# A change to a kernel

A Trainium2 kernel in raw Bass. Each change is traced through the code before it is run; then its result is given, and at the end why.

## The inputs

From the reference program:

~~~python
D_MODEL = 1024
BATCH = 1
SEQ = 512
DEPTH = 2
HEAD_DIM = 64
D_MIX = D_MODEL
DN_HEADS = 6
DN_WIDTH = DN_HEADS * HEAD_DIM
FX_HEADS = 6
FX_WIDTH = FX_HEADS * HEAD_DIM
POOL_GROUPS = 4
POOL_WIDTH = D_MIX - DN_WIDTH - FX_WIDTH
POOL_GROUP_DIM = POOL_WIDTH // POOL_GROUPS
POOL_WINDOWS = (2, 4, 8, 16)
CONV_WIDTH = 4
DN_CHUNK = 64
FX_BLOCK = 128
D_FF = 2816
N_EXPERTS = 8
TOP_K = 2
D_FF_EXPERT = 1536
N_DENSE = (DEPTH + 1) // 2
N_MOE = DEPTH // 2
EPS = 1e-6
N_IN = 4 * DN_WIDTH + 2 * DN_HEADS + 3 * FX_WIDTH + FX_HEADS + POOL_WIDTH
F32 = jnp.float32
DEPTH_2 = 1
CHUNK = 64
N_MEM = 256
A_HEADS = 8
A_HEAD_DIM = 64
A_WIDTH = A_HEADS * A_HEAD_DIM
DECAY_LORA = 64
AAA_LORA = 64
GATE_LORA = 128
LNX_EPS = 64e-5
B_BLOCKS = 8
B_WIDTH = 512
B_BLOCK_DIM = B_WIDTH // B_BLOCKS
B_CONV = 4
LRU_C = 8.0
X_HEADS = 4
X_HEAD_DIM = D_MODEL // X_HEADS
FFN_CONV = 3
NORM_EPS = 1e-6
RWKV_COLS = 3 * A_WIDTH + DECAY_LORA + AAA_LORA + GATE_LORA
_drawn_inputs = setup_inputs
def setup_inputs(seed=0):
    out = dict(first_inputs(seed))
    for name, value in second_inputs(seed + 1).items():
        if name != "x":
            out[name + "_2"] = value
    return out
def setup_inputs(seed=0):
    import zlib
    import numpy as np
    out = dict(_drawn_inputs(seed))
    spreads = {}
    factors = {'fx_qnorm': 3.849,
     'fx_knorm': 3.444,
     'b_in_2': 2.725,
     'k_k_2': 8.0,
     'k_a_2': 3.254,
     'lnx_g_2': 4.09,
     'lnx_b_2': 8.0,
     'conv_b_b_2': 3.892,
     'b_rg_a_2': 8.0,
     'b_rg_x_2': 8.0,
     'norm_x_g_2': 8.0,
     'norm_mem_g_2': 7.849,
     'ffn_conv_b_2': 33.618,
     'norm_ffn_g_2': 8.0}
    for name, (base, spread) in spreads.items():
        noise = np.random.default_rng([zlib.crc32(name.encode()), seed]).standard_normal(out[name].shape)
        drawn = base * np.exp(spread * noise) if base else spread * noise
        out[name] = __import__('jax').numpy.asarray(drawn.astype(out[name].dtype))
    for name, factor in factors.items():
        out[name] = (out[name] * factor).astype(out[name].dtype)
    return out
~~~

## The kernel

This version passes the check below. Parts that the changes do not touch are left out, as marked.

~~~python
import math
from contextlib import ExitStack
import concourse.bass as bass
from concourse import mybir
F32 = mybir.dt.float32
F32R = mybir.dt.float32r
ALU = mybir.AluOpType
ACT = mybir.ActivationFunctionType
AX = mybir.AxisListType
P = 128
T = 512
D = 1024
DT = D // P
TT = T // P
HD = 64
CH = 64
NCH = T // CH
# ... lines 18 to 30 left out
def turn_identity(m, pe, out, n):
    for _ in range(n):
        pe.transpose(out, m.ident[:, :], m.ident[:, :])
# ... lines 34 to 42 left out
    def sem(self, name):
        s = self.m.free_sems.pop() if self.m.free_sems else self.nc.alloc_semaphore(f"{name}_{self.what}_{len(self.sems)}")
        self.sems.append(s)
        return s
# ... lines 47 to 89 left out
def setup_phase(m, persist):
# ... lines 91 to 94 left out
    m.early = Early(m, EARLY_AT)
# ... lines 96 to 101 left out
    m.act_hi = persist.sb("act_hi", [P, DT, T], F32R)
    m.lo_at = -(-nc.sbuf_base // 32) * 32
    m.act_lo = persist.sb("act_lo", [P, DT, T], F32R)
    m.eps = persist.sb("eps", [P, 1])
    mask_buffers(m, persist)
    with Phase(m, "setup") as ph:
        stage = ph.sb("stage", [P, stages, P])
        xs = ph.sb("xs", [P, TT, D])
        ps = ph.banks()
# ... lines 111 to 115 left out
        for names, src, n, width, twice in rows:
            for v, name in enumerate(names):
                m.columns[name] = at + v * n
            done = 0
# ... lines 120 to 147 left out
        jobs = [(m.xT[:, k, :], k, T) for k in range(DT)] + [(m.params[:, s * P:(s + 1) * P], s, P) for s in range(stages)]
# ... lines 149 to 162 left out
        def _(dve):
            for n in range(0, len(jobs), 2):
                dst, bank, w = jobs[n]
# ... lines 166 to 168 left out
        def _(act):
# ... lines 170 to 172 left out
            for n in range(1, len(jobs), 2):
                dst, bank, w = jobs[n]
                act.wait_ge(turned, n + 1)
                act.activation(dst, ps[:, bank, 0:w], ACT.Copy).then_inc(copied_odd, 1)
# ... lines 177 to 179 left out
class Deferred:
    def __init__(self, m, ph, ps, x, gain, hi, lo, n=T, full=None, rstd=None, keep=None):
        self.m, self.x, self.gain, self.hi, self.lo, self.n = m, x, gain, hi, lo, n
        self.known = rstd is not None
        self.rstd = rstd if self.known else keep if keep is not None else ph.sb("rstd", [P, n])
        self.hi_done, self.done = ph.sem("x_rounded"), ph.sem("x_split")
        if not self.known:
            self.sq = full if full is not None else ph.sb("sq", [P, DT, n])
            self.sums = ps[:, 0, 0:n]
            self.squared, self.added, self.added_high, self.added_all, self.summed, self.root = (
                ph.sem(s) for s in ("squared", "added", "added_high", "added_all", "summed", "root"))
    def ready(self, t):
        return t + 1
# ... lines 193 to 200 stand in the diff
            for k in range(DT):
                act.activation(self.sq[:, k, :], self.x[:, k, :], ACT.Square).then_inc(self.squared, 1)
    def root_of_sums(self, act):
        if not self.known:
# ... lines 205 to 217 left out
            dve.wait_ge(self.added, DT // 2 - 1)
            dve.wait_ge(self.added_high, DT // 2 - 1)
            dve.tensor_tensor(self.sq[:, 0, :], self.sq[:, 0, :], self.sq[:, DT // 2, :], ALU.add).then_inc(self.added_all, 1)
    def sum_up(self, pe):
# ... lines 222 to 229 stand in the diff
    def rest_tiles(self, dve):
        if not self.known:
            high = DT // 2
            for n, k in enumerate(range(high + 1, DT)):
# ... lines 234 to 236 left out
                dve.tensor_tensor(self.sq[:, high, :], self.sq[:, high, :], self.sq[:, k, :], ALU.add).then_inc(self.added_high, 1)
    def root_ready(self, dve):
        if not self.known:
            dve.wait_ge(self.root, 2)
class Split:
    late = ()
    def __init__(self, ph, tiles, hi, lo):
        self.tiles, self.hi, self.lo = tiles, hi, lo
# ... lines 245 to 255 stand in the diff
        pass
    def rest_tiles(self, dve):
        pass
    def root_of_sums(self, act):
        pass
    def add_up(self, pool):
        pass
    def add_all(self, dve):
        pass
    def sum_up(self, pe):
        pass
    def root_ready(self, dve):
# ... lines 268 to 280 stand in the diff
            act.activation(self.hi[:, t, :], self.z[:, t, :], ACT.Copy).then_inc(self.rounded, 1)
    def rest_tiles(self, dve):
        dve.wait_ge(self.rooted, 1)
        for t in self.late:
            dve.tensor_tensor(self.z[:, t, :], self.z[:, t, :], self.logs[:, t, :], ALU.mult).then_inc(self.scaled, 1)
        for t in self.late:
            dve.wait_ge(self.rounded, t + 1)
            dve.tensor_tensor(self.lo[:, t, :], self.z[:, t, :], self.hi[:, t, :].bitcast(F32), ALU.subtract).then_inc(self.done, 1)
def norm_of(m, gain, hi=None, lo=None, full=None, rstd=None, keep=None):
    return lambda ph, ps: Deferred(m, ph, ps, m.xT, gain, m.act_hi if hi is None else hi, m.act_lo if lo is None else lo,
                                   full=full, rstd=rstd, keep=keep)
# ... lines 292 to 296 left out
class Early:
    def __init__(self, m, at):
        self.tile = m.nc.alloc_sbuf_tensor_at("early", [P, EARLY], F32, offset=at)
        self.landed, self.sent = m.nc.alloc_semaphore("early_landed"), 0
    def load(self, sp, sources):
        kt, width, at = sources[0].shape[1], sum(src.shape[2] for src in sources), 0
# ... lines 303 to 306 left out
    def view(self, kt, width):
        return self.tile[:, 0:kt * width].rearrange("p (k n) -> p k n", k=kt)
class Job:
    def __init__(self, groups, nf, load, hi, lo, dve, act=None, kt=DT, n=T, loads=(1, 1), after=None, tiles_a_group=1):
        self.groups, self.nf, self.load, self.hi, self.lo = groups, nf, load, hi, lo
        self.dve, self.act, self.kt, self.n, self.loads = dve, act, kt, n, loads
        self.after, self.tiles_a_group = after, tiles_a_group
        self.taken, self.base, self.begin, self.needs, self.by_rows = None, None, None, None, False
        self.heads = halves_of(nf)[0]
# ... lines 316 to 318 left out
    def view(self, buffer, q):
        if self.by_rows:
            size = self.heads * self.nf * P
            return buffer[:, q * size:(q + 1) * size].rearrange("p (k n) -> p k n", k=self.heads)
        tiles = self.half(q)
        return buffer[:, self.kt * P * tiles.start:self.kt * P * tiles.stop].rearrange("p (k n) -> p k n", k=self.kt)
# ... lines 325 to 340 left out
def dense_phase(m, make_jobs, what="dense", first=None, then=None, slot_size=SLOT):
    nc = m.nc
    with Phase(m, what) as ph:
        raw = [ph.sb(f"raw{s}", [P, slot_size]) for s in range(2)]
        w_hi = [ph.sb(f"w_hi{s}", [P, slot_size], F32R) for s in range(2)]
        w_lo = [ph.sb(f"w_lo{s}", [P, slot_size], F32R) for s in range(2)]
        ps = ph.banks()
# ... lines 348 to 353 stand in the diff
        early_landed = m.early.sent
        block = ph.enter_context(nc.Block())
        group0, land0 = [], []
        g = 0
        at = [[0, 0], [0, 0]]
        for job in jobs:
            group0.append(g)
            land0.append([list(x) for x in at])
# ... lines 362 to 371 left out
        def bank(j, k):
            return 4 * ((group0[j] + k) % 2)
        def is_early(j, i, k):
            return j == 0 and k == 0 and isinstance(i, int) and i == 0
        def raw_view(j, i, k, q):
            if q == 0 and is_early(j, i, k):
# ... lines 378 to 383 stand in the diff
                def body(i, k, j=j, job=job):
                    slot, unit, _ = place(j, i, k)
                    sp.wait_ge(split, unit * 2 + 2)
                    sources = job.load(i * 2 + k)
                    assert len(sources) == sum(job.loads)
                    for q in range(2):
                        first = 0
                        if q == 0 and is_early(j, i, k):
                            sp.nop().then_inc(landed[slot][q], 16)
                            continue
                        for src in sources[:job.loads[0]] if q == 0 else sources[job.loads[0]:]:
                            width = src.shape[2]
                            sp.dma_start(job.view(raw[slot], q)[:, :, first:first + width], src).then_inc(landed[slot][q], 16)
                            first += width
                over_groups(sp, job.groups, body, peel=j == 0 or job.begin is not None, middle=job.begin)
            if then:
                sp.wait_ge(split, 5)
                m.early.load(sp, then)
        if first:
            @block.gpsimd
            def _(pool):
                first.add_up(pool)
# ... lines 406 to 414 stand in the diff
            for j, job in enumerate(jobs):
                looped = (job.groups - 1) // 2
                peeled = bool(first) and j == 0 and looped > 0
                def pair(i, j=j, begins=False):
                    split_group(j, i, 1)
                    if begins:
                        after_second(eng)
                        if extra:
                            extra(eng, 0, -1)
                        split_group(j, i + 1, 0)
                        at_first(eng)
                    if extra and isinstance(i, int):
                        extra(eng, j, 2 * i)
                    empty(j, i, 0)
                    if not begins:
                        split_group(j, i + 1, 0)
                    if extra and isinstance(i, int):
                        extra(eng, j, 2 * i + 1)
                    empty(j, i, 1)
                if peeled:
                    pair(0, begins=True)
                if looped - peeled > 1:
                    with eng.Fori(int(peeled), looped) as i:
                        pair(i)
                elif looped - peeled:
                    pair(int(peeled))
                for g in range(2 * looped, job.groups):
                    if g + 1 < job.groups:
                        split_group(j, (g + 1) // 2, (g + 1) % 2)
                    elif j + 1 < len(jobs):
                        split_group(j + 1, 0, 0)
                    if first and j == 0 and g == 0:
                        after_second(eng)
                        at_first(eng)
                    if extra:
                        extra(eng, j, g)
                    empty(j, g // 2, g % 2)
        @block.scalar
        def _(act):
            def round_unit(j, i, k, halves=(0, 1)):
                slot, unit, land = place(j, i, k)
                act.wait_ge(full, unit + 1)
                for q in halves:
                    if q == 0 and is_early(j, i, k):
                        act.wait_ge(m.early.landed, early_landed)
                    act.wait_ge(landed[slot][q], land[q])
                    act.activation(jobs[j].view(w_hi[slot], q), raw_view(j, i, k, q), ACT.Copy).then_inc(rounded, 1)
            def empty(j, i, k):
# ... lines 463 to 469 stand in the diff
            dve.nop().then_inc(split, 4)
            dve.nop().then_inc(taken, 2)
            def rest_unit(j, i, k, halves=(0, 1)):
                slot, unit, _ = place(j, i, k)
                for q in halves:
                    dve.wait_ge(rounded, unit * 2 + (q + 1))
                    dve.tensor_tensor(jobs[j].view(w_lo[slot], q), raw_view(j, i, k, q), jobs[j].view(w_hi[slot], q).bitcast(F32),
                                      ALU.subtract).then_inc(split, 1)
            def empty(j, i, k):
# ... lines 479 to 489 stand in the diff
                    if aside and j == 0 and begins:
                        aside.tensor(pe, 0, 0, -1)
                    pe.wait_ge(taken, i * 2 + (group0[j] + k + 1))
                    slot, unit, _ = place(j, i, k)
                    for f in range(2 if job.by_rows else 0):
                        out = ps[:, bank(j, k) + f, 0:job.nf * P]
                        for t in range(job.kt):
                            q, at = t // job.heads, t % job.heads
                            if f == 0 and at == 0:
                                pe.wait_ge(split, unit * 2 + (q + 5))
                            hi, lo = (job.view(w[slot], q)[:, at, :] for w in (w_hi, w_lo))
                            x_hi, x_lo = (x[:, t, f * P:(f + 1) * P] for x in (job.hi, job.lo))
                            pe.matmul(out, x_hi, lo, start=t == 0, stop=False)
                            pe.matmul(out, x_lo, hi, start=False, stop=False)
                            last = pe.matmul(out, x_hi, hi, start=False, stop=t == job.kt - 1)
# ... lines 505 to 513 stand in the diff
                        out = ps[:, bank(j, k) + f, 0:job.n]
                        for t in tiles:
                            x_hi, x_lo = job.hi[:, t, :], job.lo[:, t, :]
                            if begins and f == 0:
                                if j == 0 and first and (not late or t in late):
                                    pe.wait_ge(first.done, first.ready(t))
                                if job.after is not None and t % job.tiles_a_group == 0:
                                    pe.wait_ge(taken, 2 + group0[job.after] + t // job.tiles_a_group + 1)
                            at = f - job.half(q).start
                            cols = slice(at * P, (at + 1) * P)
                            begin, end = t == passes[0][0], t == passes[-1][-1]
# ... lines 525 to 568 left out
def ffn_phase(m, then):
    gate, up, down = m.ins["ffn_gate"][0], m.ins["ffn_up"][0], m.ins["ffn_down"][0]
    half = 11
    def jobs(ph, ps, norm):
        buffers, jobs = swiglu_buffers(ph, half), []
# ... lines 574 to 581 left out
    m.before = persist.sb("before", [P, CH])
# ... lines 583 to 603 left out
    def keep(view, base, pattern, mult, op=ALU.is_ge, fill=0.0):
# ... lines 605 to 629 left out
def chunk_phase(m, r):
    nc = m.nc
    H, pairs = r.heads, r.heads // 2
    L = 6
    with Phase(m, "chunk") as ph:
# ... lines 635 to 637 left out
        ps = ph.banks()
# ... lines 639 to 676 left out
        def _(pe):
# ... lines 678 to 755 left out
            order = [(l, p) for l in range(1, L) for p in range(pairs)]
# ... lines 757 to 831 left out
        ps = ph.banks()
# ... lines 833 to 887 left out
def read_phase(m, r, then):
    nc = m.nc
    pairs = r.heads // 2
    with Phase(m, "read") as ph:
        ps = ph.banks()
        begun, full, kept = ph.sem("begun"), ph.sem("full"), ph.sem("kept")
# ... lines 894 to 931 left out
def turn_part(m, ph, ps, pairs, n=T, banks=8):
    nt = n // P
    tiles = [(src, dst, tile) for src, dst, k in pairs for tile in range(k)]
    turned, kept = ph.sem("turned"), ph.sem("kept")
    def tensor(pe):
        for k, (src, _, tile) in enumerate(tiles):
            if k >= banks:
                pe.wait_ge(kept, k - banks + 1)
            for t in range(nt):
                last = pe.transpose(ps[:, k % banks, t * P:(t + 1) * P], src[:, tile, t * P:(t + 1) * P], m.ident[:, :])
            last.then_inc(turned, 1)
# ... lines 943 to 958 left out
def plain_job(m, w, first, groups, nf, dst, hi=None, lo=None, **more):
    def load(g):
        return two_loads(k_major(w), g * (nf * P) + first, nf)
    def dve(eng, g, b, n):
        size = more.get("n", T)
        view, norm = more["ps"][:, b:b + nf, 0:size], more.get("norm")
# ... lines 965 to 967 left out
    return Job(groups, nf, load, hi if hi is not None else m.act_hi, lo if lo is not None else m.act_lo, dve, n=more.get("n", T))
def add_job(m, w, ps, nf=2):
# ... lines 970 to 978 left out
HALF = DT // 2
COLS = 3 * P
def woven_phase(m, what, make_groups, first, make_aside):
    nc = m.nc
    with Phase(m, what) as ph:
        raw = [m.early.view(HALF, COLS)] + [ph.sb(f"raw{s}", [P, HALF, COLS]) for s in range(1, 3)]
        w_hi = [ph.sb(f"w_hi{s}", [P, HALF, COLS], F32R) for s in range(2)]
        w_lo = [ph.sb(f"w_lo{s}", [P, HALF, COLS], F32R) for s in range(2)]
# ... lines 987 to 993 stand in the diff
        halves = [(g, k) for g in range(len(groups)) for k in range(2)]
        N = len(halves)
        bank = lambda g: 4 * (g % 2)
        early_landed = m.early.sent
        landed_by, total = [], [0, 0, 0]
        for h, (g, _) in enumerate(halves):
            total[h % 3] += 16 * len(groups[g].sources) if h else 0
            landed_by.append(total[h % 3])
        @block.sync
        def _(sp):
            aside.sync(sp)
            for h, (g, k) in enumerate(halves):
                if h == 0:
                    continue
                if h >= 3:
                    sp.wait_ge(split, h - 2)
                at = 0
                for src in groups[g].sources:
                    width = src.shape[2]
                    sp.dma_start(raw[h % 3][:, :, at:at + width], src[:, k * HALF:(k + 1) * HALF, :]).then_inc(landed[h % 3], 16)
                    at += width
                assert at == COLS
        @block.gpsimd
        def _(pool):
            norm.add_up(pool)
            aside.gpsimd(pool)
        @block.scalar
# ... lines 1021 to 1035 stand in the diff
                round_half(h + 2)
                if h == 0:
                    norm.root_of_sums(act)
                aside.scalar(act, h)
        @block.vector
        def _(dve):
            def rest_half(h):
                if h < N:
# ... lines 1044 to 1051 stand in the diff
            for h in range(N):
                rest_half(h + 2)
                g, k = halves[h]
                if g == 0 and k:
                    norm.root_ready(dve)
                if k:
                    dve.wait_ge(full, h + 1)
                    aside.start(dve, g)
                    groups[g].evict(dve, bank(g)).then_inc(taken, 1)
# ... lines 1061 to 1069 stand in the diff
                    for t in range(HALF):
                        x = k * HALF + t
                        if g == 0 and f == 0:
                            pe.wait_ge(norm.done, norm.ready(x))
                        hi, lo = (w[h % 2][:, t, f * P:(f + 1) * P] for w in (w_hi, w_lo))
                        pe.matmul(out, lo, m.act_hi[:, x, :], start=x == 0, stop=False)
                        pe.matmul(out, hi, m.act_lo[:, x, :], start=False, stop=False)
                        last = pe.matmul(out, hi, m.act_hi[:, x, :], start=False, stop=x == DT - 1)
                    if f == 2:
                        last.then_inc(full, 1)
# ... lines 1080 to 1083 left out
def dn_aside(m, ph, ps, taken, l, mix, s, r, fx):
# ... lines 1085 to 1092 left out
    small, late = fab[:, 1:4], fab[:, 3]
# ... lines 1094 to 1098 left out
        ph.sem(n) for n in ("tap", "conv", "silu", "squared", "summed", "logged", "rooted", "normed"))
    (fsquared, fsummed, flogged, frooted, fnormed) = (
        ph.sem(n) for n in ("fsquared", "fsummed", "flogged", "frooted", "fnormed"))
    g_act, g_dve, rows_done, spread, made, turned, kept = (
        ph.sem(n) for n in ("g_act", "g_dve", "rows_done", "spread", "made", "turned", "kept"))
    f_act, f_dve, gated = (ph.sem(n) for n in ("f_act", "f_dve", "gated"))
    masks_done = ph.sem("masks_done") if l == 0 else None
    consts, landed, pooled, p_full, p_kept = (ph.sem(n) for n in ("consts", "landed", "pooled", "p_full", "p_kept"))
# ... lines 1107 to 1158 left out
    def keep(act, n, dst, p, bank=7):
# ... lines 1160 to 1360 left out
    def turn(pe, src, p, bank=7):
# ... lines 1362 to 1431 left out
def forget_attention_part(m, ph, ps, r, fx, masked):
# ... lines 1433 to 1437 left out
        ph.sem(s) for s in ("v_turned", "v_kept", "even_copied", "even_own", "odd_own", "odd_keys"))
    scored, causal, topped, exped, inverse, normed, turned, kept, out_full, out_kept = (
        ph.sem(s) for s in ("scored", "causal", "topped", "exped", "inverse", "normed", "turned", "kept", "out_full", "out_kept"))
    low, high = slice(0, HD), slice(HD, P)
# ... lines 1442 to 1501 left out
    def tensor(pe, n):
        if n == -1:
            for p in range(3):
                if p >= 2:
                    pe.wait_ge(v_kept, p - 1)
                for t in range(TT):
                    last = pe.transpose(ps[:, 4 + p % 2, t * P:(t + 1) * P], v[:, p, t * P:(t + 1) * P], m.ident[:, :])
                last.then_inc(v_turned, 1)
        if n == 0:
            pe.wait_ge(v_kept, 3)
        if 0 <= n < PIECES:
            scores(pe, n)
        if 0 <= n - LAG < PIECES:
            turn_back(pe, n - LAG)
        if n >= LAG + TT and (n - LAG) % TT == 0:
            out_of(pe, (n - LAG) // TT - 1)
# ... lines 1518 to 1571 left out
def dn_core_phase(m, layer, r, fx, ready, then):
    nc = m.nc
    pairs, L = 3, 6
    with Phase(m, "core") as ph:
# ... lines 1576 to 1579 left out
        ps = ph.banks()
# ... lines 1581 to 1589 left out
        weighed, squared, summed, logged, rounded, split = (
# ... lines 1591 to 1609 left out
        order = [(l, p) for l in range(1, L) for p in range(pairs)]
# ... lines 1611 to 1907 left out
def mixer(m, l, then, route=None):
    w = m.ins["w_in"][l]
    with Phase(m, "mix") as mix:
# ... lines 1911 to 1917 left out
        r.heads, r.decayed = 6, True
# ... lines 1919 to 1922 left out
        with Phase(m, "dn") as s:
# ... lines 1924 to 1931 left out
            r.last = s.sb("last", [P, 3, NCH])
            def groups(ph, ps, norm):
                def trio(first, dst):
                    def evict(dve, b):
                        view = ps[:, b:b + 3, :]
# ... lines 1937 to 1969 left out
class Route:
    EARLY = 6
    GAIN = "norm2_1"
    def __init__(self, m):
        self.m = m
        self.h = m.nc.alloc_sbuf_tensor_at("route_h", [P, DT, T], F32, offset=ROUTE_AT)
        self.hi = m.nc.alloc_sbuf_tensor_at("route_hi", [P, DT, T], F32R, offset=ROUTE_AT + DT * T * 4)
        self.ring = m.nc.alloc_sbuf_tensor_at("route_sq", [P, 3, T], F32, offset=ROUTE_AT + 2 * DT * T * 4)
        self.squared, self.added, self.weighted, self.rounded, self.split = (
            m.nc.alloc_semaphore(f"route_{n}") for n in ("squared", "added", "weighted", "rounded", "split"))
    def place_rest(self, at):
        self.end = at + self.EARLY * T * 4
# ... lines 1982 to 2020 left out
def route_phase(m, route, x_tok, x_rows, place, lists, table, slots, spare, piece):
    nc = m.nc
    E, N = EXPERTS, ITEM_COLS
    assert ITEMS <= N
    with Phase(m, "route") as ph:
# ... lines 2026 to 2028 left out
        w_hi, w_lo = ph.sb("w_hi", [P, DT, E], F32R), ph.sb("w_lo", [P, DT, E], F32R)
# ... lines 2030 to 2040 left out
        tiles, more, begin, end = (ph.sb(n, [P, 1]) for n in ("tiles", "more", "begin", "end"))
        mine, shift, before = (ph.sb(n, [P, N]) for n in ("mine", "shift", "before"))
        RUN, PROB, NTH, ONE = (slice(32 * q, 32 * q + E) for q in range(4))
        DEEP = 3 * 32 + E
        ps = ph.banks()
        (consts, filled, parts, summed, root, full, by_expert_done, logits_full, centred, exped, turned, kept, stored) = (
            ph.sem(n) for n in ("consts", "filled", "parts", "summed", "root", "full", "by_expert_done", "logits_full", "centred", "exped",
                                "turned", "kept", "stored"))
# ... lines 2049 to 2052 left out
        RING = 5
# ... lines 2054 to 2139 left out
            pe.wait_ge(v_done, STEPS["tiles"])
# ... lines 2141 to 2211 left out
            assert n == STEPS["tiles"]
# ... lines 2213 to 2233 left out
def experts_phase(m, x_rows, y_rows, place, lists, table, slots, spare, piece, then):
    nc = m.nc
    PAIRS = 3
    A, B = 2 * PAIRS, 4
    U = A + B
    RING = 5
    assert 2 * U % RING == 0
    SLOT_A, SLOT_B = DT * BANK, 6 * BANK
# ... lines 2242 to 2248 left out
        raw = [ph.sb(f"raw{s}", [P, SLOT_A // 2]) for s in range(RING)]
        w_hi = [ph.sb(f"w_hi{s}", [P, SLOT_A], F32R) for s in range(2)]
        w_lo = [ph.sb(f"w_lo{s}", [P, SLOT_A], F32R) for s in range(2)]
# ... lines 2252 to 2261 left out
        ps = ph.banks()
        landed = [ph.sem(f"landed{s}") for s in range(RING)]
        (rounded, split, used, raw_used, picked, listed, list_kept, rows_asked, xg_turned, xg_rounded, xg_done, weighed, way_step, way_made,
         silu_done, h_done, h_turned, ht_rounded, ht_done, ho_done, y_kept_first, y_kept_second, y_asked, y_free, all_sent, tile_turned, tile_added) = (
            ph.sem(s) for s in ("rounded", "split", "used", "raw_used", "picked", "listed", "list_kept", "rows_asked", "xg_turned", "xg_rounded",
                                "xg_done", "weighed", "way_step", "way_made", "silu_done", "h_done", "h_turned", "ht_rounded", "ht_done", "ho_done",
                                "y_kept_first", "y_kept_second", "y_asked", "y_free", "all_sent", "tile_turned", "tile_added"))
# ... lines 2269 to 2352 left out
            def round_half(i, v, q):
                n = halves(v)
                ring = (2 * v + q) % RING
                act.wait_ge(landed[ring], landed_by(i, 2 * v + q))
                if q == 0:
                    act.wait_ge(used, i * U + (v + 1))
                s = slice(q * n, (q + 1) * n)
                act.activation(w_hi[v % 2][:, s], raw[ring][:, 0:n], ACT.Copy).then_inc(rounded, 1)
# ... lines 2361 to 2394 left out
            def rest_half(i, v, q):
                n = halves(v)
                s = slice(q * n, (q + 1) * n)
                dve.wait_ge(rounded, i * (2 * U) + (2 * v + q + 1))
                dve.tensor_tensor(w_lo[v % 2][:, s], raw[(2 * v + q) % RING][:, 0:n], w_hi[v % 2][:, s].bitcast(F32),
                                  ALU.subtract).then_inc(split, 1)
# ... lines 2401 to 2584 left out
class SideTiles:
    def __init__(self, m, gain, rstd, weights, rows, at):
        place = lambda name, shape, offset: m.nc.alloc_sbuf_tensor_at(m.name(name), shape, F32, offset=offset)
        self.m, self.gain, self.rstd, self.weights, self.rows = m, gain, rstd, weights, rows
        low, high = (place(f"side_h{q}", [P, DT // 2, T], (m.hi_at, m.lo_at)[q]) for q in range(2))
# ... lines 2590 to 2593 left out
        self.landed, self.stored = ([m.nc.alloc_semaphore(f"{n}{q}") for q in range(2)] for n in ("side_landed", "side_stored"))
        self.weighted, self.full, self.kept, self.scaled = (
            m.nc.alloc_semaphore(n) for n in ("side_weighted", "side_full", "side_kept", "side_scaled"))
# ... lines 2597 to 2606 left out
    def tensor(self, pe, ps, n, steps=range(DT)):
        for k in steps:
            if n == 0:
                pe.wait_ge(self.weighted, k + 1)
            if k == 0:
                pe.wait_ge(self.landed[n % 2], 16 * (n // 2 + 1))
                if n >= 2:
                    pe.wait_ge(self.kept, n - 1)
            last = pe.matmul(ps[:, 6 + n % 2, :], self.w[n % 2][:, k, :], self.h[k], start=k == 0, stop=k == DT - 1)
            if k == DT - 1:
                last.then_inc(self.full, 1)
# ... lines 2618 to 2622 left out
    def scale(self, pool, n):
        pool.wait_ge(self.kept, n + 1)
        pool.tensor_tensor(self.stage[n % 2][:, :], self.stage[n % 2][:, :], self.rstd[:, :], ALU.mult).then_inc(self.scaled, 1)
# ... lines 2626 to 2631 left out
    gelu, out, landed, conv, lam_a, lam_v, full, sig, v_done, a_done = (
        ph.sem(s) for s in ("gelu", "out", "landed", "conv", "lam_a", "lam_v", "full", "sig", "v_done", "a_done"))
# ... lines 2634 to 2637 left out
    bank = lambda n: n % 6
    def tensor(pe, n):
        j = n % N
        if n == 0:
            pe.wait_ge(landed, 32)
        pe.wait_ge(conv, 4 * (j + 1))
        if n >= 6:
            pe.wait_ge(sig, n - 5)
        w = wx if n >= N else wa
        pe.matmul(ps[0:HD, bank(n), :], w[0:HD, j, :], xb[0:HD, j, :], start=True, stop=True).then_inc(full, 1)
        pe.wait_ge(full, 2 * n + 1)
        pe.matmul(ps[HD:P, bank(n), :], w[HD:P, j, :], xb[HD:P, j, :], start=True, stop=True).then_inc(full, 1)
# ... lines 2650 to 2739 left out
        ps = ph.banks()
# ... lines 2741 to 2782 left out
        self.landed = m.nc.alloc_semaphore("lora_landed")
# ... lines 2784 to 2791 left out
        wa, wg, landed = lora.wa, lora.wg, lora.landed
        ps = ph.banks()
        full, kept, scaled = (ph.sem(s) for s in ("full", "kept", "scaled"))
# ... lines 2795 to 2827 left out
        ps = ph.banks()
# ... lines 2829 to 2893 left out
    scanned, before, a_done, v_done = (ph.sem(s) for s in ("scanned", "before", "a_done", "v_done"))
# ... lines 2895 to 2928 left out
        ps = ph.banks()
        scale = rw_scale_part(m, ph, rw, ld, kk, b, bd, kd, r.last)
        turned, kept = ph.sem("turned"), ph.sem("kept")
        block = ph.enter_context(m.nc.Block())
        tiles = [(v, r.v_tok, j, 0) for j in range(N)] + [(kk, r.a_tok, j, 3) for j in range(N)]
# ... lines 2934 to 2966 left out
ASIDE_BANKS = (2, 3, 6, 7)
# ... lines 2968 to 2970 left out
    (summed, centred, squared, logged, rooted, normed, shifted, gated, rounded, lo_done, weighed, eps_done) = (
        ph.sem(f"out_{s}") for s in ("summed", "centred", "squared", "logged", "rooted", "normed", "shifted", "gated", "rounded",
                                     "lo_done", "weighed", "eps_done"))
    mem_landed, mem_squared, mem_logged, mem_rooted, mem_scaled, mem_turned, mem_rounded, mem_done = (
        ph.sem(f"mem_{s}") for s in ("landed", "squared", "logged", "rooted", "scaled", "turned", "rounded", "done"))
    bank = lambda j: ps[:, ASIDE_BANKS[j], :]
# ... lines 2977 to 2984 left out
    def tensor(pe, job, group, f):
        if (job, group, f) == (0, 0, -1):
            for j in range(N):
                pe.matmul(bank(j), m.pair_ones[:, :], y[:, j, :], start=True, stop=True).then_inc(summed, 1)
        if (job, group, f) == (0, 0, 1):
            for j in range(N):
                pe.wait_ge(squared, j + 1)
                pe.matmul(bank(j), m.pair_ones[:, :], sq[:, j, :], start=True, stop=True).then_inc(summed, 1)
        if (job, group, f) == (3, 1, 1):
            for k in range(DT):
                for t in range(2):
                    if k == 0:
                        pe.wait_ge(mem_scaled, t + 1)
                    last = pe.transpose(mem_bank(k)[:, t * P:(t + 1) * P], rows[:, t, k * P:(k + 1) * P], m.ident[:, :])
                if k % 2:
                    last.then_inc(mem_turned, 1)
# ... lines 3001 to 3063 left out
    part.load_memory, part.lo_done, part.tiles = load_memory, lo_done, N
# ... lines 3065 to 3070 left out
        view = ps[:, b:b + nf, :]
# ... lines 3072 to 3078 left out
    job = Job(groups, nf, load, m.act_hi, m.act_lo, dve, act)
# ... lines 3080 to 3118 left out
            r.last = s.sb("last", [P, 4, NCH])
# ... lines 3120 to 3211 left out
        ps = ph.banks()
# ... lines 3213 to 3311 left out
    job = Job(D // (NF * P), NF, load, x_hi, x_lo, dve)
# ... lines 3313 to 3368 left out
class LastNorm:
    def __init__(self, m, gain):
# ... lines 3371 to 3373 left out
        self.squared, self.weighted, self.added = (m.nc.alloc_semaphore(f"last_{n}") for n in ("squared", "weighted", "added"))
# ... lines 3375 to 3482 left out
~~~

## The check

Each version is built for the chip and then run in the instruction-level simulator with its race detector on. The run must end, and the outputs must be finite and agree with the reference within bounds. A version can fail by a data race, a semaphore race, a deadlock, NaN or inf, wrong values, a read of memory that it has not written, or a refusal by the build. The simulator fills memory that was never written with NaN and refuses most reads of bytes that still belong to an earlier tile.

## Change 1, to the kernel above

~~~diff
--- before.py
+++ after.py
@@ -193,8 +193,14 @@
     late = ()
     def times(self, ap, nf):
         return self.rstd[:, :].unsqueeze(1).to_broadcast([P, nf, self.n])
-    def roots(self, act):
+    order = tuple(range(DT))
+    weights_before = {1: 0, 2: 1}
+    def rounded_tile(self, pe, t):
+        pe.wait_ge(self.hi_done, t + 1)
+    def roots(self, act, weights):
         for k in range(DT):
+            if k in self.weights_before:
+                weights(act, self.weights_before[k])
             act.activation(self.hi[:, k, :], self.x[:, k, :], ACT.Copy, scale=col(self.m, self.gain, k)).then_inc(self.hi_done, 1)
     def round_tiles(self, act):
         if not self.known:
@@ -222,8 +228,10 @@
         if not self.known:
             pe.wait_ge(self.added_all, 1)
             pe.matmul(self.sums, self.m.ones[:, :], self.sq[:, 0, :], start=True, stop=True).then_inc(self.summed, 1)
-    def scale(self, dve):
+    def scale(self, dve, weights):
         for k in range(DT):
+            if k in self.weights_before:
+                weights(dve, self.weights_before[k])
             dve.wait_ge(self.hi_done, k + 1)
             dve.scalar_tensor_tensor(out=self.lo[:, k, :], in0=self.x[:, k, :], scalar=col(self.m, self.gain, k),
                                      in1=self.hi[:, k, :].bitcast(F32), op0=ALU.mult, op1=ALU.subtract).then_inc(self.done, 1)
@@ -245,11 +253,19 @@
         self.rounded, self.done = ph.sem("y_rounded"), ph.sem("y_done")
     def ready(self, t):
         return t + 1
-    def roots(self, act):
+    order = tuple(range(DT))
+    weights_before = {1: 0, 2: 1}
+    def rounded_tile(self, pe, t):
+        pe.wait_ge(self.rounded, t + 1)
+    def roots(self, act, weights):
         for t, y in enumerate(self.tiles):
+            if t in self.weights_before:
+                weights(act, self.weights_before[t])
             act.activation(self.hi[:, t, :], y, ACT.Copy).then_inc(self.rounded, 1)
-    def scale(self, dve):
+    def scale(self, dve, weights):
         for t, y in enumerate(self.tiles):
+            if t in self.weights_before:
+                weights(dve, self.weights_before[t])
             dve.wait_ge(self.rounded, t + 1)
             dve.tensor_tensor(self.lo[:, t, :], y, self.hi[:, t, :].bitcast(F32), ALU.subtract).then_inc(self.done, 1)
     def round_tiles(self, act):
@@ -268,13 +284,17 @@
         pass
 class LateSplit(Split):
     late = (0, 1, 2)
+    order = (4, 5, 6, 7, 3)
     def __init__(self, ph, z, logs, hi, lo):
         self.z, self.logs, self.hi, self.lo = z, logs, hi, lo
         self.rooted, self.scaled, self.rounded, self.done = (ph.sem(f"z_{n}") for n in ("rooted", "scaled", "rounded", "done"))
-    def roots(self, act):
+    def roots(self, act, weights):
+        weights(act, 0)
+        weights(act, 1)
         act.activation(self.logs, self.logs, ACT.Exp, scale=-0.5).then_inc(self.rooted, 1)
-    def scale(self, dve):
-        pass
+    def scale(self, dve, weights):
+        weights(dve, 0)
+        weights(dve, 1)
     def round_tiles(self, act):
         for t in self.late:
             act.wait_ge(self.scaled, t + 1)
@@ -348,6 +368,8 @@
         landed = [[ph.sem(f"landed{s}{q}") for q in range(2)] for s in range(2)]
         first = first and first(ph, ps[:, 7:8])
         rounded, split, full, taken = (ph.sem(s) for s in ("rounded", "split", "full", "taken"))
+        if first:
+            part_rounded, part_split = ph.sem("part_rounded"), ph.sem("part_split")
         jobs = make_jobs(ph, ps, first)
         jobs, aside = jobs if isinstance(jobs, tuple) else (jobs, None)
         assert all(job.kt * job.nf * P <= slot_size for job in jobs)
@@ -378,6 +400,12 @@
                 return m.early.view(jobs[0].kt, jobs[0].heads * P)
             return jobs[j].view(raw[(group0[j] + k) % 2], q)
         assert jobs[0].loads[0] == 1
+        half_kt = jobs[0].kt // 2
+        parts = [range(0, half_kt), range(half_kt, jobs[0].kt)]
+        if first:
+            parts = parts if first.order[0] in parts[0] else parts[::-1]
+        def part_of(view, n):
+            return view[:, parts[n].start:parts[n].stop, :]
         @block.sync
         def _(sp):
             for j, job in enumerate(jobs):
@@ -406,9 +434,10 @@
                 if aside:
                     aside.gpsimd(pool)
         def walk(eng, split_group, empty, before, then, at_first, after_second, extra):
-            split_group(0, 0, 0, (0,))
             if first:
                 before(eng)
+            else:
+                split_group(0, 0, 0, (0,))
             split_group(0, 0, 0, (1,))
             if first:
                 then(eng)
@@ -463,7 +492,15 @@
                 if jobs[j].act:
                     act.wait_ge(full, i * 2 + (group0[j] + k + 3))
                     jobs[j].act(act, i * 2 + k, bank(j, k), i * 2 + (k + 1))
-            walk(act, round_unit, empty, first and first.roots, first and first.round_tiles, first and first.root_of_sums,
+            def round_part(act, n):
+                if n == 0:
+                    act.wait_ge(m.early.landed, early_landed)
+                act.activation(part_of(jobs[0].view(w_hi[0], 0), n), part_of(raw_view(0, 0, 0, 0), n), ACT.Copy
+                               ).then_inc(rounded if n else part_rounded, 1)
+            def opening(act):
+                act.wait_ge(full, 1)
+                first.roots(act, round_part)
+            walk(act, round_unit, empty, opening, first and first.round_tiles, first and first.root_of_sums,
                  lambda act: None, aside and aside.scalar)
         @block.vector
         def _(dve):
@@ -479,11 +516,62 @@
                 dve.wait_ge(full, i * 2 + (group0[j] + k + 3))
                 dve.wait_ge(taken, i * 2 + (group0[j] + k + 2))
                 jobs[j].dve(dve, i * 2 + k, bank(j, k), i * 2 + (k + 1)).then_inc(taken, 1)
-            walk(dve, rest_unit, empty, first and first.scale, first and first.rest_tiles, first and first.root_ready,
+            def rest_part(dve, n):
+                dve.wait_ge(rounded if n else part_rounded, 1)
+                dve.tensor_tensor(part_of(jobs[0].view(w_lo[0], 0), n), part_of(raw_view(0, 0, 0, 0), n),
+                                  part_of(jobs[0].view(w_hi[0], 0), n).bitcast(F32), ALU.subtract).then_inc(split if n else part_split, 1)
+            def opening(dve):
+                first.scale(dve, rest_part)
+            walk(dve, rest_unit, empty, opening, first and first.rest_tiles, first and first.root_ready,
                  first and first.add_all, aside and aside.vector)
         @block.tensor
         def _(pe):
+            def open_tile(out, job, order):
+                hi, lo = job.view(w_hi[0], 0), job.view(w_lo[0], 0)
+                def product(w, x, t, begin=False, end=False):
+                    return pe.matmul(out, w[:, t, 0:P], x[:, t, :], start=begin, stop=end)
+                def high(n):
+                    t = order[n]
+                    pe.wait_ge(part_rounded if t in parts[0] else rounded, 1)
+                    if t not in first.late and not first.late:
+                        first.rounded_tile(pe, t)
+                    product(hi, job.hi, t, begin=n == 0)
+                def low_weight(n):
+                    t = order[n]
+                    if t in parts[0]:
+                        pe.wait_ge(part_split, 1)
+                    else:
+                        pe.wait_ge(split, 5)
+                    return product(lo, job.hi, t)
+                def low_tile(n):
+                    t = order[n]
+                    if not first.late:
+                        pe.wait_ge(first.done, first.ready(t))
+                    return product(hi, job.lo, t, end=n == len(order) - 1 and not first.late)
+                high(0)
+                if first.late:
+                    for n in range(1, len(order)):
+                        high(n)
+                        low_tile(n - 1)
+                    low_tile(len(order) - 1)
+                    for n in range(len(order)):
+                        last = low_weight(n)
+                    return last
+                low_tile(0)
+                high(1)
+                low_weight(0)
+                low_weight(1)
+                low_tile(1)
+                high(2)
+                for n in range(2, len(order)):
+                    if n + 1 < len(order):
+                        high(n + 1)
+                    low_weight(n)
+                    last = low_tile(n)
+                return last
             pe.nop().then_inc(full, 2)
+            if first:
+                turn_identity(m, pe, ps[:, bank(0, 0), 0:P], 8)
             for j, job in enumerate(jobs):
                 def body(i, k, j=j, job=job):
                     begins = k == 0 and isinstance(i, int) and i == 0
@@ -505,9 +593,17 @@
                         if f:
                             last.then_inc(full, 1)
                     late = first.late if begins and j == 0 and first else ()
-                    passes = [] if job.by_rows else [[t for t in range(job.kt) if t not in late]] + ([late] if late else [])
+                    opens = begins and j == 0 and first
+                    ready = list(first.order) if opens else [t for t in range(job.kt)]
+                    passes = [] if job.by_rows else [ready] + ([late] if late else [])
                     for tiles, f in [(tiles, f) for tiles in passes for f in range(job.nf)]:
                         q = int(f >= job.heads)
+                        if opens and f == 0 and tiles is passes[0]:
+                            assert job.heads == 1 and job.after is None
+                            last = open_tile(ps[:, bank(j, k), 0:job.n], job, ready)
+                            if aside:
+                                aside.tensor(pe, 0, 0, 0)
+                            continue
                         if f in (0, job.heads) and tiles is passes[0]:
                             pe.wait_ge(split, unit * 2 + (q + 5))
                         hi, lo = job.view(w_hi[slot], q), job.view(w_lo[slot], q)
@@ -987,7 +1083,10 @@
         ps = ph.banks()
         landed = [ph.sem(f"landed{s}") for s in range(3)]
         norm = first(ph, ps[:, 7:8])
+        norm.weights_before = {1: 0, 4: 1}
         rounded, split, full, taken = (ph.sem(s) for s in ("rounded", "split", "full", "taken"))
+        part_rounded, part_split = ph.sem("part_rounded"), ph.sem("part_split")
+        parts = [slice(0, P), slice(P, COLS)]
         groups = make_groups(ph, ps, norm)
         aside = make_aside(ph, ps, taken)
         block = ph.enter_context(nc.Block())
@@ -1021,15 +1120,15 @@
         def _(act):
             def round_half(h):
                 if h < N:
-                    if h:
-                        act.wait_ge(landed[h % 3], landed_by[h])
-                    else:
-                        act.wait_ge(m.early.landed, early_landed)
+                    act.wait_ge(landed[h % 3], landed_by[h])
                     if h >= 2:
                         act.wait_ge(full, h - 1)
                     act.activation(w_hi[h % 2][:, :, :], raw[h % 3][:, :, :], ACT.Copy).then_inc(rounded, 1)
-            round_half(0)
-            norm.roots(act)
+            def round_part(act, n):
+                if n == 0:
+                    act.wait_ge(m.early.landed, early_landed)
+                act.activation(w_hi[0][:, :, parts[n]], raw[0][:, :, parts[n]], ACT.Copy).then_inc(rounded if n else part_rounded, 1)
+            norm.roots(act, round_part)
             round_half(1)
             norm.round_tiles(act)
             for h in range(N):
@@ -1044,8 +1143,11 @@
                     dve.wait_ge(rounded, h + 1)
                     dve.tensor_tensor(w_lo[h % 2][:, :, :], raw[h % 3][:, :, :], w_hi[h % 2][:, :, :].bitcast(F32),
                                       ALU.subtract).then_inc(split, 1)
-            rest_half(0)
-            norm.scale(dve)
+            def rest_part(dve, n):
+                dve.wait_ge(rounded if n else part_rounded, 1)
+                dve.tensor_tensor(w_lo[0][:, :, parts[n]], raw[0][:, :, parts[n]], w_hi[0][:, :, parts[n]].bitcast(F32),
+                                  ALU.subtract).then_inc(split if n else part_split, 1)
+            norm.scale(dve, rest_part)
             rest_half(1)
             norm.rest_tiles(dve)
             norm.add_all(dve)
@@ -1061,9 +1163,48 @@
                 aside.vector(dve, h)
         @block.tensor
         def _(pe):
+            turn_identity(m, pe, ps[:, bank(0), 0:P], 8)
+            def open_half():
+                def product(f, w, x, t, begin=False):
+                    return pe.matmul(ps[:, bank(0) + f, :], w[0][:, t, f * P:(f + 1) * P], x[:, t, :], start=begin, stop=False)
+                def high(t):
+                    norm.rounded_tile(pe, t)
+                    product(0, w_hi, m.act_hi, t, begin=t == 0)
+                def low_tile(t):
+                    pe.wait_ge(norm.done, norm.ready(t))
+                    product(0, w_hi, m.act_lo, t)
+                pe.wait_ge(part_rounded, 1)
+                high(0)
+                low_tile(0)
+                high(1)
+                pe.wait_ge(part_split, 1)
+                product(0, w_lo, m.act_hi, 0)
+                product(0, w_lo, m.act_hi, 1)
+                low_tile(1)
+                high(2)
+                high(3)
+                product(0, w_lo, m.act_hi, 2)
+                low_tile(2)
+                product(0, w_lo, m.act_hi, 3)
+                low_tile(3)
+                pe.wait_ge(rounded, 1)
+                for f in (1, 2):
+                    for t in range(HALF):
+                        product(f, w_hi, m.act_hi, t, begin=t == 0)
+                        product(f, w_hi, m.act_lo, t)
+                pe.wait_ge(split, 1)
+                for f in (1, 2):
+                    for t in range(HALF):
+                        last = product(f, w_lo, m.act_hi, t)
+                last.then_inc(full, 1)
             for h, (g, k) in enumerate(halves):
                 if k == 0 and g >= 2:
                     pe.wait_ge(taken, g - 1)
+                if h == 0:
+                    open_half()
+                    for f in range(3):
+                        aside.tensor(pe, h, f)
+                    continue
                 pe.wait_ge(split, h + 1)
                 for f in range(3):
                     out = ps[:, bank(g) + f, :]
~~~

### Trace

1. The diff, hunk by hunk.
- `Deferred`: `order`, `weights_before`, `rounded_tile`; `roots` and `scale` call back for weights. Touches hi/lo tiles, `hi_done`, `done`.
- `Split`: the same, with `rounded`, `done`. `LateSplit`: order (4,5,6,7,3), both weight parts first.
- `dense_phase`: semaphores `part_rounded`, `part_split`; `parts` cuts k of half 0 into two ranges.
- `walk`: the q=0 split is replaced by `before(eng)` when `first`.
- ACT and DVE: `round_part`, `rest_part`, `opening`.
- PE: `turn_identity` into bank 0 and `open_tile` for f=0 of the first group, ending in `continue`.
- `woven_phase`: two new semaphores, column parts 0:128 and 128:384, `round_part`, `rest_part`, `open_half`, a `continue` for h=0.

2. Dense counts on `rounded`. Part 0 increments `part_rounded`, and part 1 increments `rounded` to 1. `round_unit(0,0,0,(1,))` makes it 2. DVE waits `unit * 2 + (q + 1)` = 2 for that half, and 3 for unit 1 with q=0. These are the old totals.

3. Dense counts on `split`. The nop gives 4, part 1 gives 5, q=1 gives 6. PE at f=1 waits `unit * 2 + (q + 5)` = 6. SP waits 2, 4 and 6 for units 0, 1 and 2. At 6, unit 0 is fully consumed. The totals close.

4. Can the early tile be overwritten while part 0 is still being read? SP waits `split, 5`, which part 1 raises. DVE reads part 0 before part 1, and the Trainium skill states that the VectorE queue is strict FIFO and that an op starts only after the previous pipe empties, except for unheld neighbours. Here `dve.wait_ge(rounded if n else part_rounded, 1)` and at least one tile instruction lie between the parts for `Deferred` and `Split`. For `LateSplit` they are adjacent, both in one stream. Completion of the second after the first follows from one pipe in order. ACT's reads end before `part_rounded` and `rounded`, on which DVE waited. Closed as far as the engine model goes.

5. `landed[0][0]` is no longer awaited for the first unit. SP still adds 16 by nop, and the next wait on that slot needs that 16 plus its own DMA increments. No subset meets it. The data itself is guarded by `act.wait_ge(m.early.landed, early_landed)` in part 0, and part 1 follows on the same engine.

6. The ACT opening for `Deferred`: wait full≥1, hi0, weights 0, hi1, weights 1, hi2 and so on. DVE: hi_done≥1, lo0, part_rounded≥1, w_lo part 0, lo1, rounded≥1, w_lo part 1. Neither waits for PE beyond the nop `full` of 2, which PE issues before the transposes. No cycle appears.

7. `open_tile` without late tiles, kt=8, parts 0..3 and 4..7. high(0) starts the bank, then low_tile(0), high(1), low_weight(0), low_weight(1), low_tile(1), high(2). At n=2: high(3), low_weight(2), low_tile(2). At n=3: high(4), which waits `rounded` ≥ 1, then the two lows. At n=4, low_weight waits split≥5. At n=7 there is no high; low_weight(7) and low_tile(7) follow with stop true, and that is the last product. Each tile gets exactly three products. `rounded_tile` precedes every read of hi, and `first.done` precedes every read of lo. The later f=1 pass reads tiles all awaited here.

8. `LateSplit`: order[0]=4 is not in 0..3, so `parts[::-1]` makes 4..7 part 0. Tile 3 waits `rounded` and later split≥5. high(0) starts, no product stops, and the late pass on tiles 0,1,2 stops at 2. The late pass at f=0 waits `first.done` for t in late. Its weights lie in part 1, already awaited. For f=1, `begin` is t==4, the first of the new `ready`. Products: 15 plus 9, covering all eight tiles three times.

9. Is tile count or width wrong for some caller? `order` is range(DT) whatever `kt` is, and `assert job.heads == 1 and job.after is None` must hold for every opening job. `halves_of` and most callers are left out. A caller with four tiles or two heads would break; no printed line shows one.

10. The dense `continue` skips the hidden tail for f=0 of the first pass. The aside call is repeated by hand. The `full` increment of a group should belong to its last f, but those lines are left out. No printed line shows a loss.

11. `turn_identity` writes `ps[:, bank(0, 0), 0:P]` before `pe.wait_ge(taken, ...)`. Does ACT or DVE touch bank 0 then? The norm uses bank 7 and the printed output aside banks 2, 3, 6, 7. DVE evicts bank 0 only after `full` ≥ 3. The following `start` product overwrites; the Trainium skill says such a product clears the bank's bits first. Both transpose operands are SBUF `m.ident`, the form other transposes use.

12. Woven counts. `rounded`: part 1 gives 1, `round_half(1)` gives 2, `rest_half(1)` waits h+1=2. `split`: part 1 gives 1, and half 1 gives 2, as PE waits at h=1. `round_half(2)` waits full≥1, raised by the last of `open_half`. Middle trip h=3: SP waits split≥1 before writing raw[0], the early tile; step 4 applies. The dropped branch for h=0 in `round_half` is safe, since all remaining calls have h≥1.

13. Is w_hi[0] safe at h=2? ACT waits full≥1. PE had waited `part_rounded`, `part_split`, `rounded` and `split`, so DVE's reads of w_hi[0] are over as well. w_lo[0] is rewritten after rounded≥3, which follows the same point.

14. `open_half` products. f=0: hi·hi for 0..3, hi·lo for 0..3, lo·hi for 0..3, start only at t=0. f=1 and f=2: w_hi with both x parts, start at t=0, then w_lo with act_hi. Banks 0, 1, 2. Each f has 12 products, and half 1 adds 12 with stop at x=7. Tiles were awaited through `norm.rounded_tile` and `norm.done` before f=1. `weights_before` {1:0, 4:1}: ACT rounds tiles 1..3 without needing part 1, so PE reaches `rounded` without blocking anybody.

15. What does the woven `continue` at h=0 remove? The old loop ends in four left-out lines, 1080 to 1083. They hold at least `aside.tensor`, and somewhere PE must call `norm.sum_up(pe)`, because ACT at h=0 calls `norm.root_of_sums(act)`. If that call sat under h=0, it would now be skipped and ACT would stall. If it is at h=1, ACT stalls only until PE ends half 1, whose `round_half(1)` is already issued, so nothing hangs. The lines are left out; the replacement reproduces only the aside call. This stays an open risk.

16. The aside calls at h=0 move behind all three f. `aside.tensor(pe, 0, f)` keeps its order, and `full` rises earlier relative to it. ACT's wait for full≥1 in `round_half(2)` does not need the aside. No printed cycle.

17. Weighing. Counts, accumulation flags and buffer reuse close in both phases. The riskiest new access is PE reading w_lo in parts; `pe.wait_ge(part_split, 1)` in both phases, with `pe.wait_ge(split, 5)` in dense and `pe.wait_ge(split, 1)` in woven, close it. What remains is unseen: a skipped `sum_up` (hang), or a caller breaking the assert (build). No printed line leads to a failure, so a pass is forecast.

Verdict before the run: it passes the check (chance of passing: 77 in 100).

### Result

The version passed the check.

## Why change 1 passed

A near version failed with a data race:

~~~text
RaceCondition: Single-core race (core 0)
WRITE(proj_5_3_w_hi0) without proper synchronization with prior op READ(proj_5_3_w_hi0) which is PE instruction #45, but this WRITE is only synchronized with PE instructions through #35.
Prior Instruction I-903 :  PE Matmult wait:S[x_split_proj_5_4]>=1 out=[dt.float32@proj_5_psum_set:[[4096, 128], [1, 512]]] in=[dt.float32r@keep_1_7_act_lo_set:[[4096, 128], [1, 512]], dt.float32r@proj_5_3_w_hi0_set:[[1536, 128], [1, 128]]] start_tensor_calc=False stop_tensor_calc=False tile_size=(128, 128) tile_position=(0, 0) 
[cut]
~~~

From that version to this one:

~~~diff
--- before.py
+++ after.py
@@ -1167,5 +1167,5 @@
             def open_half():
                 def product(f, w, x, t, begin=False):
-                    pe.matmul(ps[:, bank(0) + f, :], w[0][:, t, f * P:(f + 1) * P], x[:, t, :], start=begin, stop=False)
+                    return pe.matmul(ps[:, bank(0) + f, :], w[0][:, t, f * P:(f + 1) * P], x[:, t, :], start=begin, stop=False)
                 def high(t):
                     norm.rounded_tile(pe, t)
@@ -1196,5 +1196,6 @@
                 for f in (1, 2):
                     for t in range(HALF):
-                        product(f, w_lo, m.act_hi, t)
+                        last = product(f, w_lo, m.act_hi, t)
+                last.then_inc(full, 1)
             for h, (g, k) in enumerate(halves):
                 if k == 0 and g >= 2:
@@ -1202,5 +1203,4 @@
                 if h == 0:
                     open_half()
-                    pe.nop().then_inc(full, 1)
                     for f in range(3):
                         aside.tensor(pe, h, f)
~~~

The tightest place is the reuse of `w_hi[0]` in `woven_phase`. At h = 2, ACT executes `act.wait_ge(full, h - 1)`, that is full >= 1, and then overwrites `w_hi[0]`. PE reads that buffer in `open_half` for 4 tiles × 3 columns × 2 products, 24 matmuls, with 12 more reading `w_lo[0]`. The increment must therefore mean that these matmuls have completed. `last = product(f, w_lo, m.act_hi, t)` followed by `last.then_inc(full, 1)` attaches it to the final matmul.

The near version raised the same semaphore with `pe.nop().then_inc(full, 1)`. The Trainium skill's PSUM page gives the rule: a nop is a sequencer instruction, and its increment can fire once earlier work is dispatched but not complete, while an increment on a matmul fires on completion. The tensor engine page adds that matmuls complete in program order, so the last one covers the rest.

The message agrees. The write to `proj_5_3_w_hi0` was ordered only through PE #35, while read #45 was still open. That read takes `act_lo` and waits for `x_split_proj_5_4` >= 1, so it is likely `low_tile(0)`. The message does not name the writer; it is likely ACT's `round_half(2)`. The added `return` in `product` gives the caller an instruction to attach to.

On a chip. No chip run of this version is shown, and a pass in the simulator leaves that open.

The trace in hindsight. Steps 12 and 13 decided it: full >= 1 is "raised by the last of `open_half`", and ACT waits for it before reusing `w_hi[0]`. They did not state why the increment belongs on the matmul and not on a bare `nop`, and step 17 ranked the part-wise reads of `w_lo` as riskier than this release. Steps 9, 10 and 15 rested on left-out lines. The pass settles their doubts for this build: no caller broke the assert, and neither a lost `full` increment nor a skipped `sum_up` stalled the run.

To carry over. When a rewritten matmul sequence releases a buffer through a semaphore, check that the increment is attached to the last matmul that covers the reads, to a later matmul or to a drain, and not to a trailing `nop` with no covering wait or drain of PE before it.
